# The SSD within-chunk decay exponent: engine used for the forward-direction bias add out of PSUM

A Trainium2 kernel in Tile, reviewed for correctness before it was run.

## The reference

~~~python
import math
import jax, jax.numpy as jnp
from jax import lax
import numpy as np
D_MODEL = 1024
BATCH = 1
SEQ = 512
DEPTH = 1
CTX_LEN = 256
GRID_W = 64
N_ATTN_HEADS = 16
QK_NOPE_DIM = 64
QK_ROPE_DIM = 32
V_HEAD_DIM = 64
Q_LORA_RANK = 384
KV_LORA_RANK = 256
ROPE_THETA = 10000.0
Q_BLOCK = 128
ATTN_SCALE = (QK_NOPE_DIM + QK_ROPE_DIM) ** -0.5
N_SSD_HEADS = 16
SSD_HEAD_DIM = 64
SSD_GROUPS = 2
HEADS_PER_GROUP = N_SSD_HEADS // SSD_GROUPS
SSD_STATE = 128
SSD_CONV = 5
SSD_CHUNK = 128
D_INNER = N_SSD_HEADS * SSD_HEAD_DIM
GN = SSD_GROUPS * SSD_STATE
XBC_WIDTH = D_INNER + 2 * GN
ATTN_WIDTH = N_ATTN_HEADS * V_HEAD_DIM
MIX_WIDTH = ATTN_WIDTH + D_INNER
D_FF = 2816
FFN_CONV = 3
N_MOD = 6
EPS = 1e-6
IN_SPLITS = (Q_LORA_RANK, KV_LORA_RANK, QK_ROPE_DIM, D_INNER, XBC_WIDTH, 2 * N_SSD_HEADS)
IN_WIDTH = sum(IN_SPLITS)
IN_OFFSETS = tuple(int(o) for o in np.cumsum(IN_SPLITS)[:-1])
kernel_name = "hybrid_mla_ssd_diffusion_layer"
def rms_norm(x, w):
    xf = x.astype(jnp.float32)
    y = xf * lax.rsqrt(jnp.mean(xf * xf, axis=-1, keepdims=True) + EPS)
    return (y * w.astype(jnp.float32)).astype(x.dtype)
def modulate(h, shift, scale):
    return h * (1 + scale) + shift
def in_split(h):
    return jnp.split(h, IN_OFFSETS, axis=-1)
def depthwise_conv(x, w, b):
    k = w.shape[0]
    out = lax.conv_general_dilated(
        x, w[:, None, :].astype(x.dtype), window_strides=(1,), padding=((k // 2, k // 2),),
        dimension_numbers=("NWC", "WIO", "NWC"), feature_group_count=x.shape[-1])
    return out + b
def axial_rope_tables(seq_len):
    n_rows = seq_len // GRID_W
    row = jnp.repeat(jnp.arange(n_rows), GRID_W).astype(jnp.float32)
    col = jnp.tile(jnp.arange(GRID_W), n_rows).astype(jnp.float32)
    axis_dim = QK_ROPE_DIM // 2
    inv_freq = ROPE_THETA ** (-jnp.arange(0, axis_dim, 2, dtype=jnp.float32) / axis_dim)
    ang_r = row[:, None] * inv_freq
    ang_c = col[:, None] * inv_freq
    ang = jnp.concatenate([ang_r, ang_r, ang_c, ang_c], axis=-1)
    return jnp.cos(ang), jnp.sin(ang)
def rotate_half_axial(x):
    def rh(t):
        a, b = jnp.split(t, 2, axis=-1)
        return jnp.concatenate([-b, a], axis=-1)
    xr, xc = jnp.split(x, 2, axis=-1)
    return jnp.concatenate([rh(xr), rh(xc)], axis=-1)
def apply_rope(x, cos, sin):
    xf = x.astype(jnp.float32)
    return (xf * cos + rotate_half_axial(xf) * sin).astype(x.dtype)
def mla_queries(cq, q_norm_w, w_q_up):
    b, l, _ = cq.shape
    q = (rms_norm(cq, q_norm_w) @ w_q_up).reshape(b, l, N_ATTN_HEADS, QK_NOPE_DIM + QK_ROPE_DIM)
    return q[..., :QK_NOPE_DIM], q[..., QK_NOPE_DIM:]
def mla_keys_values(ckv, kv_norm_w, w_kv_up):
    b, l, _ = ckv.shape
    kv = (rms_norm(ckv, kv_norm_w) @ w_kv_up).reshape(b, l, N_ATTN_HEADS, QK_NOPE_DIM + V_HEAD_DIM)
    return kv[..., :QK_NOPE_DIM], kv[..., QK_NOPE_DIM:]
def attend(q_nope, q_rope, k_nope, k_rope, v):
    s = (jnp.einsum("bqhd,bkhd->bhqk", q_nope, k_nope)
         + jnp.einsum("bqhr,bkr->bhqk", q_rope, k_rope)) * ATTN_SCALE
    p = jax.nn.softmax(s.astype(jnp.float32), axis=-1).astype(v.dtype)
    return jnp.einsum("bhqk,bkhd->bqhd", p, v)
def latent_attention(q_nope, q_rope, k_nope, k_rope, v):
    b, s, h, _ = q_nope.shape
    nb = s // Q_BLOCK
    def to_blocks(t):
        return jnp.moveaxis(t.reshape(b, nb, Q_BLOCK, *t.shape[2:]), 1, 0)
    out = lax.map(lambda qb: attend(qb[0], qb[1], k_nope, k_rope, v),
                  (to_blocks(q_nope), to_blocks(q_rope)))
    return jnp.moveaxis(out, 0, 1).reshape(b, s, h * V_HEAD_DIM)
def ssd_prepare(xbc, dt_raw, conv_w, conv_b, dt_bias):
    b, l, _ = xbc.shape
    xbc = jax.nn.silu(depthwise_conv(xbc, conv_w, conv_b))
    xs, bm, cm = jnp.split(xbc, [D_INNER, D_INNER + GN], axis=-1)
    xs = xs.reshape(b, l, SSD_GROUPS, HEADS_PER_GROUP, SSD_HEAD_DIM)
    bm = bm.reshape(b, l, SSD_GROUPS, SSD_STATE)
    cm = cm.reshape(b, l, SSD_GROUPS, SSD_STATE)
    dt = jax.nn.softplus(dt_raw.astype(jnp.float32).reshape(b, l, 2, SSD_GROUPS, HEADS_PER_GROUP)
                         + dt_bias.astype(jnp.float32).reshape(2, SSD_GROUPS, HEADS_PER_GROUP))
    return xs, bm, cm, dt
def segment_decay(cum):
    n = cum.shape[-1]
    diff = cum[..., :, None] - cum[..., None, :]
    mask = jnp.tril(jnp.ones((n, n), dtype=bool))
    return jnp.exp(jnp.where(mask, diff, -jnp.inf))
def ssd_states(xh, dt, A, bm, cm, init_state):
    b, l, g, e, p = xh.shape
    nc = l // SSD_CHUNK
    xd = (xh * dt[..., None]).reshape(b, nc, SSD_CHUNK, g, e, p)
    a_cum = jnp.cumsum(jnp.moveaxis((dt * A).reshape(b, nc, SSD_CHUNK, g, e), 2, -1), axis=-1)
    bc = bm.reshape(b, nc, SSD_CHUNK, g, -1)
    cc = cm.reshape(b, nc, SSD_CHUNK, g, -1)
    decay_to_end = jnp.exp(a_cum[..., -1:] - a_cum)
    chunk_states = jnp.einsum("bclgn,bcgel,bclgep->bcgepn", bc, decay_to_end, xd)
    states = jnp.concatenate([init_state[:, None], chunk_states], axis=1)
    chunk_cum = jnp.cumsum(jnp.pad(a_cum[..., -1], ((0, 0), (1, 0), (0, 0), (0, 0))), axis=1)
    decay_chunks = segment_decay(jnp.moveaxis(chunk_cum, 1, -1))
    states = jnp.einsum("bgezc,bcgepn->bzgepn", decay_chunks, states)
    return (xd, a_cum, bc, cc), states[:, :-1], states[:, -1]
def ssd_output(pieces, entering_states):
    xd, a_cum, bc, cc = pieces
    within = segment_decay(a_cum)
    cb = jnp.einsum("bclgn,bcsgn->bcgls", cc, bc)
    y_diag = jnp.einsum("bcgls,bcgels,bcsgep->bclgep", cb, within, xd)
    y_off = jnp.einsum("bclgn,bcgepn,bcgel->bclgep", cc, entering_states, jnp.exp(a_cum))
    b, nc, q, g, e, p = y_diag.shape
    return (y_diag + y_off).reshape(b, nc * q, g, e, p)
def ssd_finish(y, xs, z, d_skip, norm_w):
    b, l = y.shape[:2]
    y = y + d_skip.reshape(SSD_GROUPS, HEADS_PER_GROUP, 1) * xs
    y = y.reshape(b, l, D_INNER).astype(z.dtype)
    return rms_norm(y * jax.nn.silu(z), norm_w)
def conv_glu(h, w_up, conv_w, conv_b, w_down):
    gate, val = jnp.split(h @ w_up, 2, axis=-1)
    gate = depthwise_conv(gate, conv_w, conv_b)
    return (jax.nn.gelu(gate, approximate=False) * val) @ w_down
def setup_inputs(seed: int = 0) -> dict:
    key = jax.random.key(seed)
    ks = jax.random.split(key, 32)
    f32 = jnp.float32
    L = DEPTH
    def dense(k, shape, fan_in):
        return jax.random.normal(k, shape, f32) * fan_in ** -0.5
    def gain(k, shape):
        return 1.0 + 0.1 * jax.random.normal(k, shape, f32)
    def bias(k, shape):
        return 0.02 * jax.random.normal(k, shape, f32)
    dt0 = jnp.exp(jax.random.uniform(ks[15], (L, 2, N_SSD_HEADS), f32, math.log(1e-3), math.log(1e-1)))
    return {
        "x": jax.random.normal(ks[0], (BATCH, SEQ, D_MODEL), f32),
        "c": jax.random.normal(ks[1], (BATCH, D_MODEL), f32),
        "ctx": jax.random.normal(ks[2], (BATCH, CTX_LEN, D_MODEL), f32),
        "c_ctx": jax.random.normal(ks[3], (D_MODEL,), f32),
        "w_mod": dense(ks[4], (L, D_MODEL, N_MOD * D_MODEL), D_MODEL),
        "b_mod": bias(ks[5], (L, N_MOD * D_MODEL)),
        "mix_pre_norm": gain(ks[6], (L, D_MODEL)),
        "mix_post_norm": gain(ks[7], (L, D_MODEL)),
        "w_in": dense(ks[8], (L, D_MODEL, IN_WIDTH), D_MODEL),
        "q_norm": gain(ks[9], (L, Q_LORA_RANK)),
        "w_q_up": dense(ks[10], (L, Q_LORA_RANK, N_ATTN_HEADS * (QK_NOPE_DIM + QK_ROPE_DIM)), Q_LORA_RANK),
        "kv_norm": gain(ks[11], (L, KV_LORA_RANK)),
        "w_kv_up": dense(ks[12], (L, KV_LORA_RANK, N_ATTN_HEADS * (QK_NOPE_DIM + V_HEAD_DIM)), KV_LORA_RANK),
        "ssd_conv_w": dense(ks[13], (L, SSD_CONV, XBC_WIDTH), SSD_CONV),
        "ssd_conv_b": bias(ks[14], (L, XBC_WIDTH)),
        "ssd_a_log": jnp.log(jax.random.uniform(ks[16], (L, 2, N_SSD_HEADS), f32, 1.0, 16.0)),
        "ssd_dt_bias": dt0 + jnp.log(-jnp.expm1(-dt0)),
        "ssd_d": gain(ks[17], (L, N_SSD_HEADS)),
        "ssd_norm": gain(ks[18], (L, D_INNER)),
        "w_out": dense(ks[19], (L, MIX_WIDTH, D_MODEL), MIX_WIDTH),
        "ffn_pre_norm": gain(ks[20], (L, D_MODEL)),
        "ffn_post_norm": gain(ks[21], (L, D_MODEL)),
        "w_up": dense(ks[22], (L, D_MODEL, 2 * D_FF), D_MODEL),
        "ffn_conv_w": dense(ks[23], (L, FFN_CONV, D_FF), FFN_CONV),
        "ffn_conv_b": bias(ks[24], (L, D_FF)),
        "w_down": dense(ks[25], (L, D_FF, D_MODEL), D_FF),
    }
def reference(x, c, ctx, c_ctx, w_mod, b_mod, mix_pre_norm, mix_post_norm, w_in, q_norm, w_q_up,
              kv_norm, w_kv_up, ssd_conv_w, ssd_conv_b, ssd_a_log, ssd_dt_bias, ssd_d, ssd_norm, w_out,
              ffn_pre_norm, ffn_post_norm, w_up, ffn_conv_w, ffn_conv_b, w_down):
    bsz, seq, _ = x.shape
    cos, sin = axial_rope_tables(seq)
    cos_q, sin_q = cos[:, None, :], sin[:, None, :]
    def flip(t):
        return jnp.flip(t, axis=1)
    for l in range(DEPTH):
        last = l == DEPTH - 1
        mod_x = jnp.split((jax.nn.silu(c) @ w_mod[l] + b_mod[l])[:, None, :], N_MOD, axis=-1)
        mod_c = jnp.split((jax.nn.silu(c_ctx) @ w_mod[l] + b_mod[l])[None, None, :], N_MOD, axis=-1)
        cq_x, ckv_x, kr_x, z_x, xbc_x, dt_x = in_split(
            modulate(rms_norm(x, mix_pre_norm[l]), mod_x[0], mod_x[1]) @ w_in[l])
        cq_c, ckv_c, kr_c, z_c, xbc_c, dt_c = in_split(
            modulate(rms_norm(ctx, mix_pre_norm[l]), mod_c[0], mod_c[1]) @ w_in[l])
        q_nope_x, q_rope_x = mla_queries(cq_x, q_norm[l], w_q_up[l])
        q_rope_x = apply_rope(q_rope_x, cos_q, sin_q)
        k_nope_x, v_x = mla_keys_values(ckv_x, kv_norm[l], w_kv_up[l])
        k_rope_x = apply_rope(kr_x, cos, sin)
        k_nope_c, v_c = mla_keys_values(ckv_c, kv_norm[l], w_kv_up[l])
        attn_x = latent_attention(q_nope_x, q_rope_x,
                                  jnp.concatenate([k_nope_c, k_nope_x], axis=1),
                                  jnp.concatenate([kr_c, k_rope_x], axis=1),
                                  jnp.concatenate([v_c, v_x], axis=1))
        A = -jnp.exp(ssd_a_log[l].astype(jnp.float32)).reshape(2, SSD_GROUPS, HEADS_PER_GROUP)
        xs_x, b_x, c_x, dtv_x = ssd_prepare(xbc_x, dt_x, ssd_conv_w[l], ssd_conv_b[l], ssd_dt_bias[l])
        xs_c, b_c, c_c, dtv_c = ssd_prepare(xbc_c, dt_c, ssd_conv_w[l], ssd_conv_b[l], ssd_dt_bias[l])
        zero_state = jnp.zeros((bsz, SSD_GROUPS, HEADS_PER_GROUP, SSD_HEAD_DIM, SSD_STATE), xs_x.dtype)
        st_cf = ssd_states(xs_c, dtv_c[:, :, 0], A[0], b_c, c_c, zero_state)
        st_cb = ssd_states(flip(xs_c), flip(dtv_c[:, :, 1]), A[1], flip(b_c), flip(c_c), zero_state)
        st_xf = ssd_states(xs_x, dtv_x[:, :, 0], A[0], b_x, c_x, st_cf[2])
        st_xb = ssd_states(flip(xs_x), flip(dtv_x[:, :, 1]), A[1], flip(b_x), flip(c_x), st_cb[2])
        y_x = ssd_output(st_xf[0], st_xf[1]) + flip(ssd_output(st_xb[0], st_xb[1]))
        ssd_x = ssd_finish(y_x, xs_x, z_x, ssd_d[l], ssd_norm[l])
        mix_x = jnp.concatenate([attn_x, ssd_x], axis=-1) @ w_out[l]
        x = x + mod_x[2] * rms_norm(mix_x, mix_post_norm[l])
        if not last:
            q_nope_c, q_rope_c = mla_queries(cq_c, q_norm[l], w_q_up[l])
            attn_c = attend(q_nope_c, q_rope_c, k_nope_c, kr_c, v_c).reshape(bsz, -1, ATTN_WIDTH)
            y_c = ssd_output(st_cf[0], st_cf[1]) + flip(ssd_output(st_cb[0], st_cb[1]))
            ssd_c = ssd_finish(y_c, xs_c, z_c, ssd_d[l], ssd_norm[l])
            mix_c = jnp.concatenate([attn_c, ssd_c], axis=-1) @ w_out[l]
            ctx = ctx + mod_c[2] * rms_norm(mix_c, mix_post_norm[l])
            ffn_c = conv_glu(modulate(rms_norm(ctx, ffn_pre_norm[l]), mod_c[3], mod_c[4]),
                             w_up[l], ffn_conv_w[l], ffn_conv_b[l], w_down[l])
            ctx = ctx + mod_c[5] * rms_norm(ffn_c, ffn_post_norm[l])
        ffn_x = conv_glu(modulate(rms_norm(x, ffn_pre_norm[l]), mod_x[3], mod_x[4]),
                         w_up[l], ffn_conv_w[l], ffn_conv_b[l], w_down[l])
        x = x + mod_x[5] * rms_norm(ffn_x, ffn_post_norm[l])
    return x
_drawn_inputs = setup_inputs
def setup_inputs(seed=0):
    import zlib
    import numpy as np
    out = dict(_drawn_inputs(seed))
    spreads = {}
    factors = {'q_norm': 8.0,
     'kv_norm': 2.895,
     'ssd_conv_b': 14.63,
     'ssd_d': 27.823,
     'ffn_conv_b': 8.0,
     'ssd_norm': 2.955}
    for name, (base, spread) in spreads.items():
        noise = np.random.default_rng([zlib.crc32(name.encode()), seed]).standard_normal(out[name].shape)
        drawn = base * np.exp(spread * noise) if base else spread * noise
        out[name] = __import__('jax').numpy.asarray(drawn.astype(out[name].dtype))
    for name, factor in factors.items():
        out[name] = (out[name] * factor).astype(out[name].dtype)
    return out
~~~

## The kernel before

This version passed the check below.

Parts that the change does not touch are left out, as marked.

~~~python
import collections
import heapq
import math
from contextlib import ExitStack
import numpy as np
import concourse.bass as bass
import concourse.tile as tile
from concourse import mybir
F32 = mybir.dt.float32
F32R = mybir.dt.float32r
AF = mybir.ActivationFunctionType
ALU = mybir.AluOpType
AX = mybir.AxisListType
PSUM = bass.MemoryType.PSUM
P = 128
D = 1024
S = 512
CT = 256
T = S + CT
KD = D // P
NH = 16
NPAIR = NH // 2
NKT = T // P
NX = S // P
DFF = 2816
NF = DFF // P
EPS = 1e-6
SCALE = (64 + 32) ** -0.5
GRID_W = 64
PRM = {}
# ... lines 31 to 36 left out
NPRM = _o
CST = {}
# ... lines 39 to 42 left out
NCST = _o
def constants():
# ... lines 45 to 62 left out
    put("cos", np.tile(np.cos(ang).T, (8, 1)))
    put("sin", np.where(i[:, None] < 64, -1, 1) * np.tile(np.sin(ang).T, (8, 1)))
    put("sel", np.tile(np.eye(32), (2, 1)))
    return c
UNITS, EDGE, MARGIN = 212, 168, 2500
STEP = {1: 1, 2: 2, 3: 4, 4: 4}
ON_PE = 2, 4, 6
BLOCKS = 0, 2, 1, 4, 3, 6, 5, 7
IDLE = 22, 26, 22
WIDE = 64
PACE = 1.25
class Memory:
    def __init__(self, pool, plan=None):
        self.pool, self.plan, self.pieces, self.blocks = pool, plan, [], {}
    def get(self, at, shape, dt=F32):
        n = int(np.prod(shape[1:]))
        i = len(self.pieces)
        if self.plan is None:
            v = self.pool.tile([P, n], dt, name=f"piece{i}", tag=f"piece{i}", bufs=1)[: shape[0], :]
        else:
            (b, o), new = divmod(self.plan[i][0], 4), self.plan[i][1]
            if new:
                self.blocks[b] = self.pool.tile([P, 1024], dt, name=f"block{b}_{i}", tag=f"block{b}", bufs=1)
# ... lines 86 to 91 left out
class Banks:
    def __init__(self, pool):
        self.all = pool.tile([P, 4096], F32, name="banks", tag="banks", bufs=1)
# ... lines 95 to 109 left out
ENGINES = ("PE", "DVE", "Activation", "Pool", "SP")
WAITS = {("Activation", "Activation"): 75, ("Activation", "DVE"): 142, ("Activation", "PE"): 271, ("Activation", "Pool"): 170,
# ... lines 112 to 114 left out
AHEAD = 40000
DMA_START, DMA_WAIT, DMA_AHEAD, DMA_ALONE, RUN, FLYING, DMA_FULL, DMA_FILLS = 650, 910, 3000, 0.8, 80, 8, 600, 40000
def engine_of(x):
    return str(x.engine).split(".")[-1]
TABLE, TICK, WARM, BEGIN = 1340, 10240 / 3, 3060, 570
# ... lines 120 to 390 left out
def build(nc, tc, ctx, a, out, dbg=None, places=None):
    mm = nc.tensor.matmul
    act = nc.scalar.activation
    V, G = nc.vector, nc.gpsimd
    cp = ctx.enter_context(tc.tile_pool(name="cp", bufs=1))
    sl = Memory(ctx.enter_context(tc.tile_pool(name="sl", bufs=1)), places)
    bk = Banks(ctx.enter_context(tc.tile_pool(name="pp", bufs=1, space=PSUM)))
# ... lines 398 to 400 left out
    def c_(shape, name, dt=F32):
        return cp.tile(list(shape), dt, name=name, tag=name, bufs=1)
# ... lines 403 to 520 left out
    def modulated(k, xt, rB, pr, md, aa, hi, lo):
# ... lines 522 to 527 left out
        for h in pieces:
            V.scalar_tensor_tensor(out=xt[:, h], in0=xt[:, h], scalar=a_, in1=(rB if k else pr)[:, h], op0=ALU.mult, op1=ALU.mult)
            act(hi[:, h], xt[:, h], AF.Identity, bias=b_)
        if not k:
            pfree(pr)
# ... lines 533 to 562 left out
    gate = nc.dram_tensor("gate_rows", (2, NX, P, 512), F32, kind="Internal").ap()
# ... lines 564 to 641 left out
    def xbc(m):
# ... lines 643 to 647 left out
        for o, n in ((0, S), (S, CT))[: 2 if m < 10 else 1]:
            act(st[:, o : o + n], pm[:, o : o + n], AF.Identity, scale=cwh[:, m * 5 + 2 : m * 5 + 3], bias=cbh[:, m : m + 1])
            for j in (0, 1, 3, 4):
                d = j - 2
# ... lines 652 to 684 left out
            pm = pget("a")
            gemm_T(blk(w), KD, both(pm) if width == T else ((pm[:, :S], hxv),))
            rawt.append(t4(P, T) if width == T else t2())
            act(rawt[m], pm[:, :width], AF.Copy)
            pfree(pm)
            yield 8 if width == T else 5
        n_, nt = nm * P, width // P
        ssum = None
        for m in range(nm):
            sq = t4(P, T) if width == T else t2()
            act(sq, rawt[m], AF.Square)
            if ssum is None:
                ssum = sq
            else:
                G.tensor_tensor(out=ssum, in0=ssum, in1=sq, op=ALU.add)
        pS = pget("b")
        for i in range(nt):
            mm(pS[:, i : i + 1], lhsT=ssum[:, i * P : (i + 1) * P], rhs=ones[:, :1], start=True, stop=True)
        ss = small(f"ss{nt}", nt)
        V.tensor_scalar(out=ss, in0=pS[:, :nt], scalar1=n_ * EPS, scalar2=None, op0=ALU.add)
        pfree(pS)
        rb = pget("a")
        rows_of(rb, rsqrt(ss, nt), nt)
        yield 1
        g = c_([P, nm], "lg" + wn)
        V.tensor_scalar(out=g, in0=R(nrm, 0, nm), scalar1=math.sqrt(n_) * extra, scalar2=None, op0=ALU.mult)
        for m in range(nm):
            V.scalar_tensor_tensor(out=rawt[m], in0=rawt[m], scalar=g[:, m : m + 1], in1=rb[:, :width], op0=ALU.mult,
                                   op1=ALU.mult)
        pfree(rb)
        for m in range(nm):
            tx_ = t4(P, 2, S, dt=F32R)
            split(tx_[:, 0, :], tx_[:, 1, :], rawt[m][:, :S])
            (kvx if width == T else cq).append(tx_)
            if width == T:
                if m == 0:
                    kvc.append(t4(P, 2, 2, CT, dt=F32R))
                split(kvc[0][:, m, 0, :], kvc[0][:, m, 1, :], rawt[m][:, S:])
        yield 1
    kvx, kvc, cq = [], [], []
    for m in (10, 11):
        xbc(m)
    run(latent("wcq", 3, S, "qn", SCALE))
    hd_ = c_([P, 80], "hd")
    load(hd_, a["hd"].to_broadcast([P, 80]))
    dsk, dtb, alog = hd_[:, :16], hd_[:, 16:48], hd_[:, 48:]
    raw = t2()
    load(raw, a["wkd"])
    wkd = t4(P, KD, 2, 64, dt=F32R)
    split(wkd[:, :, 0, :], wkd[:, :, 1, :], raw.rearrange("p (k m) -> p k m", k=KD))
    pm = pget("a")
    gemm_T(lambda k, p_: wkd[:, k, :, :].rearrange("p s m -> p (s m)"), KD, both(pm), parts=((0, 0), (0, 1)))
    kdl, kd = t4(64, T), t4(64, T)
    act(kdl, pm[64:128, :T], AF.Copy)
    V.tensor_tensor(out=kd, in0=pm[:64, :T], in1=kdl, op=ALU.add)
    pfree(pm)
    for m in (8, 0, 1, 2, 3):
        xbc(m)
    xsc = lambda g, c: xs[g][c // 2][:, c % 2, :]
    pr = pget("b")
    mm(pr[:64, :S], lhsT=C("rot")[:64, :64], rhs=kd[:, :S], start=True, stop=True)
    kc, ks = t2(64, S), t2(64, S)
    V.tensor_tensor(out=kc[32:64], in0=kd[32:64, :S], in1=C("cos")[32:64], op=ALU.mult)
    V.tensor_tensor(out=ks[32:64], in0=pr[32:64, :S], in1=C("sin")[32:64], op=ALU.mult)
    pfree(pr)
    V.tensor_tensor(out=kd[32:64, :S], in0=kc[32:64], in1=ks[32:64], op=ALU.add)
    krx, krc = t4(96, 2, S, dt=F32R), t2(96, 2, CT, dt=F32R)
    for t in (krx, krc):
        G.memset(t[64:96].bitcast(F32), 0.0)
    split(krx[32:64, 0, :], krx[32:64, 1, :], kd[32:64, :S])
    split(krc[32:64, 0, :], krc[32:64, 1, :], kd[32:64, S:])
    tp = pget("b")
    for c in range(NKT):
        nc.tensor.transpose(tp[:, c * 32 : (c + 1) * 32], kd[:32, c * P : (c + 1) * P], ident[:32, :32])
    chunked = lambda t, o, n: t[:, o : o + n * 32].rearrange("p (c h) -> p c h", h=32)
    every = lambda t, n=32: t[:, :n].unsqueeze(1).to_broadcast([P, NKT, n])
    soft = t4(P, 960)
    sv, se, su, sl_, sm = (chunked(soft, 192 * n, NKT) for n in range(5))
    V.tensor_tensor(out=sv, in0=tp[:, :192].rearrange("p (c h) -> p c h", h=32), in1=every(dtb), op=ALU.add)
    pfree(tp)
    V.scalar_tensor_tensor(out=se, in0=sv, scalar=-1.0, in1=sv, op0=ALU.mult, op1=ALU.max)
    act(se, se, AF.Exp, scale=-1.0)
    V.tensor_scalar(out=su, in0=se, scalar1=1.0, scalar2=None, op0=ALU.add)
    act(sl_, su, AF.Ln)
    V.tensor_scalar(out=su, in0=su, scalar1=-1.0, scalar2=None, op0=ALU.add)
    V.tensor_scalar(out=sm, in0=su, scalar1=0.0, scalar2=None, op0=ALU.is_equal)
    V.tensor_tensor(out=sl_, in0=sl_, in1=sm, op=ALU.add)
    V.tensor_tensor(out=su, in0=su, in1=sm, op=ALU.add)
    V.reciprocal(out=su, in_=su)
    V.tensor_tensor(out=sl_, in0=sl_, in1=su, op=ALU.mult)
    V.tensor_tensor(out=sl_, in0=sl_, in1=se, op=ALU.mult)
    V.scalar_tensor_tensor(out=sl_, in0=sv, scalar=0.0, in1=sl_, op0=ALU.max, op1=ALU.add)
    V.tensor_scalar(out=sl_, in0=sl_, scalar1=1e-37, scalar2=None, op0=ALU.max)
    ssd5, ssd3 = t4(P, 960), t2()
    aF, aB, lnd, cum, nb = (chunked(ssd5, 192 * n, NKT) for n in range(5))
    sw, Dt, E = chunked(ssd3, 0, NKT), chunked(ssd3, 192, NKT), chunked(ssd3, 384, NX)
    G.memset(aF, 0.0)
    G.memset(aB, 0.0)
    act(alog, alog, AF.Exp)
    for t, o in ((aF, 0), (aB, 16)):
        V.scalar_tensor_tensor(out=t[:, :, o : o + 16], in0=sl_[:, :, o : o + 16], scalar=-1.0,
                               in1=every(alog[:, o:], 16), op0=ALU.mult, op1=ALU.mult)
    act(lnd, sl_, AF.Ln)
    fl = lambda t: t.rearrange("p c h -> p (c h)")
    pc, pt_ = pget("s"), pget("s")
    mm(pc[:, :192], lhsT=C("trif"), rhs=fl(aF), start=True, stop=False)
    mm(pc[:, :192], lhsT=C("trib"), rhs=fl(aB), start=False, stop=True)
    mm(pt_[:, :192], lhsT=ones, rhs=fl(aF), start=True, stop=False)
    mm(pt_[:, :192], lhsT=ones, rhs=fl(aB), start=False, stop=True)
    V.tensor_copy(fl(cum), pc[:, :192])
    V.tensor_tensor(out=nb, in0=lnd, in1=cum, op=ALU.subtract)
    V.tensor_tensor(out=fl(sw), in0=pt_[:, :192], in1=fl(nb), op=ALU.add)
    act(fl(sw), fl(sw), AF.Exp)
    act(fl(Dt), pt_[:, :192], AF.Exp)
    act(fl(E), fl(cum[:, :NX, :]), AF.Exp)
    pfree(pc, pt_)
    cbias = t2()
    nbd, skip = (cbias[:, o : o + 64].rearrange("p (c h) -> p c h", h=16) for o in (0, 64))
    dtb_ = sl_
    V.tensor_tensor(out=nbd, in0=nb[:, :NX, :16], in1=nb[:, :NX, 16:], op=ALU.subtract)
    chl = t2(P, S, dt=F32R)
    G.memset(chl[64:].bitcast(F32), 0.0)
    pq = pget("s")
    for c in range(NX):
        mm(pq[:32, c * P : (c + 1) * P], lhsT=aF[:, c, :], rhs=C("trif"), start=True, stop=False)
        mm(pq[:32, c * P : (c + 1) * P], lhsT=aB[:, c, :], rhs=C("trib"), start=False, stop=True)
    act(chl[:32], pq[:32], AF.Copy)
    V.tensor_tensor(out=chl[32:64], in0=pq[:32], in1=chl[:32], op=ALU.subtract)
    pfree(pq)
    dump("cum", fl(cum))
    def rest_of_in():
        for m in (9, 4, 5, 6, 7):
            if m == 6:
                yield from latent("wckv", 2, T, "kvn", 1.0)
            xbc(m)
            yield 8 if m < 10 else 5
    def bc(ap, n):
        return ap.unsqueeze(len(ap.shape)).to_broadcast(list(ap.shape) + [n])
    h8 = lambda ap: ap.rearrange("p (h q) -> p h q", h=8)
    y = []
    sooner = C("trib").bitcast(mybir.dt.int32).unsqueeze(1).to_broadcast([P, 2, P])
    cbd = c_([P, 2 * NX], "cbd")
    ysq = c_([P, 2 * NX], "ysq")
    def ssd(g):
        hd = lambda t, c, dir_: t[:, c, dir_ * 16 + g * 8 : dir_ * 16 + g * 8 + 8]
        BT, CTt = bct[g][:, 0, :], bct[g][:, 1, :]
        gs = slice(g * 512, g * 512 + 512)
        cp_ = t4(P, 2, S, dt=F32R)
        split(cp_[:, 0, :], cp_[:, 1, :], CTt)
        cbt, dg = t2(), t2()
        pcb = pget("s")
        for c in range(NX):
            mm(pcb[:, c * P : (c + 1) * P], lhsT=BT[:, c * P : (c + 1) * P], rhs=CTt[:, c * P : (c + 1) * P],
               start=True, stop=True)
        act(cbt, pcb, AF.Copy)
        pfree(pcb)
        G.tensor_tensor(out=dg.rearrange("p (c n) -> p c n", c=NX), in0=cbt.rearrange("p (c n) -> p c n", c=NX),
                        in1=ident.unsqueeze(1).to_broadcast([P, NX, P]), op=ALU.mult)
        V.reduce_sum(cbd[:, g * NX : g * NX + NX], dg.rearrange("p (c n) -> p c n", c=NX), axis=AX.X)
        for c in range(NX):
            V.scalar_tensor_tensor(out=skip[:, c, g * 8 : g * 8 + 8], in0=dtb_[:, c, g * 8 : g * 8 + 8],
                                   scalar=cbd[:, g * NX + c : g * NX + c + 1], in1=dsk[:, g * 8 : g * 8 + 8], op0=ALU.mult,
                                   op1=ALU.add)
        yield 1
        entering = [[None] * NX for _ in range(2)]
        steps = {0: [4, 5, 0, 1, 2, 3], 1: [5, 4, 3, 2, 1, 0]}
        state = [None, None]
        for n in range(6):
            for dir_ in range(2):
                c = steps[dir_][n]
                if n >= 2:
                    entering[dir_][c] = state[dir_]
                if n == 5:
                    continue
                new, xw = t2(), t2()
                G.tensor_tensor(out=h8(xw), in0=h8(xsc(g, c)), in1=bc(hd(sw, c, dir_), 64), op=ALU.mult)
                xwp = t2(P, 512, dt=F32R), t2(P, 512, dt=F32R)
                split(*xwp, xw, V)
                pS = pget("s")
                for part, (i, j) in enumerate(((0, 0), (1, 0), (0, 1))):
                    mm(pS, lhsT=bn[g][i][:, c, :], rhs=xwp[j], start=part == 0, stop=part == 2)
                if n == 0:
                    act(new, pS, AF.Copy)
                else:
                    G.tensor_tensor(out=h8(new), in0=h8(state[dir_]), in1=bc(hd(Dt, c, dir_), 64), op=ALU.mult)
                    V.tensor_tensor(out=new, in0=pS, in1=new, op=ALU.add)
                pfree(pS)
                state[dir_] = new
                yield 2.5
        for cp2 in range(2):
            M = [t4(P, 4, 256) for _ in range(2)]
            for e in range(8):
                h = g * 8 + e
                pdf = pget("s")
                for dir_ in range(2):
                    mm(pdf[:, dir_ * 256 : dir_ * 256 + 256],
                       lhsT=sel[:, dir_ * 16 + h : dir_ * 16 + h + 1].to_broadcast([P, P]),
                       rhs=chl[:, cp2 * 256 : cp2 * 256 + 256], start=True, stop=True)
                df, at = t2(P, 2, P), slice(cp2 * 256, cp2 * 256 + 256)
                for j in range(2):
                    V.tensor_scalar(out=df[:, j, :], in0=pdf[:, j * P : (j + 1) * P], scalar1=nbd[:, cp2 * 2 + j, h : h + 1],
                                    scalar2=None, op0=ALU.add)
                V.copy_predicated(df, sooner, pdf[:, 256:].rearrange("p (c n) -> p c n", c=2))
                pfree(pdf)
                for j in range(2):
                    act(df[:, j, :], df[:, j, :], AF.Exp, bias=nb[:, cp2 * 2 + j, 16 + h : 17 + h])
                G.tensor_tensor(out=M[e // 4][:, e % 4, :], in0=df.rearrange("p c n -> p (c n)"), in1=cbt[:, at], op=ALU.mult)
                yield 1.5
            for j in range(2):
                c = cp2 * 2 + j
                ya = t2()
                G.tensor_tensor(out=h8(ya), in0=h8(xsc(g, c)), in1=bc(skip[:, c, g * 8 : g * 8 + 8], 64), op=ALU.mult)
                for dir_ in range(2):
                    pO = pget("s")
                    ep = t2(P, 512, dt=F32R), t2(P, 512, dt=F32R)
                    split(*ep, entering[dir_][c], V)
                    for part, (i, j_) in enumerate(((0, 0), (1, 0), (0, 1))):
                        mm(pO, lhsT=cp_[:, i, c * P : (c + 1) * P], rhs=ep[j_], start=part == 0, stop=part == 2)
                    to = t2()
                    V.tensor_tensor(out=h8(to), in0=h8(pO), in1=bc(hd(E, c, dir_), 64), op=ALU.mult)
                    pfree(pO)
                    G.tensor_tensor(out=ya, in0=ya, in1=to, op=ALU.add)
                yield 3
                yd = pget("s")
                for e in range(8):
                    mm(yd[:, e * 64 : e * 64 + 64], lhsT=M[e // 4][:, e % 4, j * P : (j + 1) * P],
                       rhs=xsc(g, c)[:, e * 64 : e * 64 + 64], start=True, stop=True)
                V.tensor_tensor(out=ya, in0=yd, in1=ya, op=ALU.add)
                pfree(yd)
                if not g:
                    y.append(t4())
                zl = t2()
                load(zl, gate[g, c])
                G.tensor_tensor(out=y[c][:, gs], in0=zl, in1=ya, op=ALU.mult)
                act(ya, y[c][:, gs], AF.Square, accum_out=ysq[:, g * NX + c : g * NX + c + 1])
                yield 2.5
    yT = []
    def ssd_finish():
        for c in range(NX):
            V.scalar_tensor_tensor(out=ysq[:, c : c + 1], in0=ysq[:, c : c + 1], scalar=4 * D * EPS,
                                   in1=ysq[:, NX + c : NX + c + 1], op0=ALU.add, op1=ALU.add)
            r = rsqrt(ysq[:, c : c + 1], 1)
            V.tensor_scalar(out=r, in0=r, scalar1=math.sqrt(D), scalar2=None, op0=ALU.mult)
            if c % 2:
                act(y[c], y[c], AF.Copy, scale=r)
            else:
                V.tensor_scalar(out=y[c], in0=y[c], scalar1=r, scalar2=None, op0=ALU.mult)
            yield 2
        for k in range(KD):
            tp = pget("s")
            for c in range(NX):
                nc.tensor.transpose(tp[:, c * P : (c + 1) * P], y[c][:, k * P : (k + 1) * P], ident)
            if k % 2 == 0:
                yT.append(t4(P, 2, S))
            act(yT[k // 2][:, k % 2, :], tp, AF.Copy, scale=R("ssdn", k))
            pfree(tp)
            yield 1
        for k in range(KD):
            dump(f"yT{k}", yT[k // 2][:, k % 2, :])
    kvt = lambda k, p_, i: kvx[k][:, p_, i * P : (i + 1) * P] if i < NX else kvc[0][:, k, p_, (i - NX) * P : (i - NX + 1) * P]
    cqv = lambda k, p_: cq[k][:, p_, :]
    attn = []
    r32 = lambda ap: ap.bitcast(F32)
    vN, rope, ready = {}, {}, {}
    def project(hp):
        if hp % 4 == 0:
            vN[hp // 4] = vn = [t4(P, 2, 512) for _ in range(3)]
            wv = [weight(a["wv"][hp // 4, k], 512, G) for k in range(2)]
            for i in range(NKT):
                pm = pget("p")
                for k in range(2):
                    for xp, wp in ((0, 0), (0, 1), (1, 0)):
                        mm(pm, lhsT=kvt(k, xp, i), rhs=wv[k][wp], start=(k == 0 and wp == 0 and xp == 0),
                           stop=(k == 1 and xp == 1))
                act(vn[i // 2][:, i % 2, :], pm, AF.Copy)
                pfree(pm)
                yield 1.3
        if hp % 2 == 0:
            wr_ = weight(a["wqr"][hp // 2], 384, G)
            pq = pget("p")
            gemm_T(blk(wr_), 3, ((pq, cqv),))
            qr, qsn = t2(), t2()
            act(qr, pq, AF.Copy)
            for to, of in ((slice(0, 64), slice(64, 128)), (slice(64, 128), slice(0, 64))):
                V.tensor_tensor(out=qsn[to], in0=pq[of], in1=C("sin")[to], op=ALU.mult)
            pfree(pq)
            G.tensor_tensor(out=qr, in0=qr, in1=C("cos"), op=ALU.mult)
            G.tensor_tensor(out=qr, in0=qr, in1=qsn, op=ALU.add)
            rope[hp // 2] = qrs = t4(P, 2, S, dt=F32R)
            split(qrs[:, 0, :], qrs[:, 1, :], qr)
            yield 3
        qrs = rope[hp // 2]
        wq = weight(a["wqn"][hp], 384, G)
        qt = [t4(P, 2, S, dt=F32R) for _ in range(2)]
        kx = [t4(P, 2, S, dt=F32R) for _ in range(2)]
        kcj = [t2(P, 2, CT, dt=F32R) for _ in range(2)]
        pq = pget("p")
        gemm_T(blk(wq), 3, ((pq, cqv),))
        split(qt[0][:, 0, :], qt[0][:, 1, :], pq)
        pfree(pq)
        wk = weight(a["wk"][hp], 256, G)
        yield 2
        pk = pget("p")
        gemm_T(blk(wk), 2, ((pk, lambda k, p_: kvx[k][:, p_, :]),))
        split(kx[0][:, 0, :], kx[0][:, 1, :], pk)
        pfree(pk)
        pk = pget("p")
        gemm_T(blk(wk), 2, ((pk[:, :CT], lambda k, p_: kvc[0][:, k, p_, :]),))
        split(kcj[0][:, 0, :], kcj[0][:, 1, :], pk[:, :CT])
        pfree(pk)
        for t_ in (qt, kx, kcj):
            nc.sync.dma_start(out=r32(t_[1][:64]), in_=r32(t_[0][64:128]))
        for j in range(2):
            r0 = ((hp % 2) * 2 + j) * 16
            for o in range(2):
                nc.sync.dma_start(out=r32(qt[j][64 + 16 * o : 80 + 16 * o]), in_=r32(qrs[64 * o + r0 : 64 * o + r0 + 16]))
            nc.sync.dma_start(out=r32(qt[j][96:128]), in_=r32(krx[64:96]))
            nc.sync.dma_start(out=r32(kx[j][64:128]), in_=r32(krx[32:96]))
            nc.sync.dma_start(out=r32(kcj[j][64:128]), in_=r32(krc[32:96]))
        vsx, vsc = t4(P, NX, 4, 64, dt=F32R), t2(P, 2, 4, 64, dt=F32R)
        for i in range(3):
            dst = vsx[:, 2 * i : 2 * i + 2] if i < 2 else vsc
            vin = vN[hp // 4][i][:, :, (hp % 4) * P : (hp % 4 + 1) * P].rearrange("p c (s d) -> p c s d", s=2)
            act(dst[:, :, 0:4:3, :], vin, AF.Copy)
            G.tensor_tensor(out=dst[:, :, 1:3, :], in0=vin, in1=dst[:, :, 0:4:3, :], op=ALU.subtract)
        ready[hp] = list(zip(qt, kx, kcj)), (vsx, vsc)
        yield 2.5
    def scores(qkk, qi, sum_):
        q_, kx_, kc_ = qkk
        sc = pget("sc")
        ox, oc = (0, S) if bk.held[id(sc)][2][0] % 512 == 0 else (CT, 0)
        for part, (x_, y_) in enumerate(((0, 0), (0, 1), (1, 0))):
            for o, n, kk in ((ox, S, kx_), (oc, CT, kc_)):
                mm(sc[:, o : o + n], lhsT=q_[:, x_, qi * P : (qi + 1) * P], rhs=kk[:, y_, :], start=part == 0, stop=part == 2)
        nm = small("nm")
        V.reduce_max(nm, sc[:, :T], axis=AX.X, negate=True)
        pe = t4(P, T)
        act(pe, sc[:, :T], AF.Exp, bias=nm, scale=1.0, accum_out=sum_)
        pfree(sc)
        return pe, ox, oc
    def transposed(pe, ox, oc, pT, q2):
        pTh, pTl, pTc = pT
        qs_ = slice(q2 * P, (q2 + 1) * P)
        tx, tc_ = pget("t"), pget("t")
        for c in range(NKT):
            o = (c if c < NX else c - NX) * P
            s_ = (ox if c < NX else oc) + o
            nc.tensor.transpose((tx if c < NX else tc_)[:, o : o + P], pe[:, s_ : s_ + P], ident)
        tv, tw = tx.rearrange("p (c q) -> p c q", c=NX), tc_[:, :CT].rearrange("p (c q) -> p c q", c=2)
        split(pTh[:, :, qs_], pTl[:, :, qs_], tv)
        split(pTc[:, 0, :, qs_], pTc[:, 1, :, qs_], tw)
        pfree(tx, tc_)
    def weighted(po, pT, vs, j, half):
        vst = lambda c: (vs[0][:, c] if c < NX else vs[1][:, c - NX])[:, 2 * j : 2 * j + 2, :].rearrange("p s d -> p (s d)")
        for part in range(2):
            for c in range(NKT):
                rhs = pT[part][:, c, :] if c < NX else pT[2][:, part, c - NX, :]
                mm(po[:, half * 256 : half * 256 + 256], lhsT=vst(c), rhs=rhs, start=(part == 0 and c == 0),
                   stop=(part == 1 and c == NKT - 1))
    def turned(w):
        V.transpose(out=w[:, 1, :], in_=w[:, 0, :])
        return [w[b * 32 : b * 32 + 8, 1, :] for b in range(4)]
    def pair_of_heads(hp, ahead):
        if hp not in ready:
            yield from project(hp)
        heads, vs = ready.pop(hp)
        if hp % 2 == 0:
            attn.append(t4(P, 2, S))
        at = attn[hp // 2][:, hp % 2, :]
        sums, inv = t2(P, 2, 32), t2()
        G.memset(sums[:, 0, 2 * NX :], 0.0)
        back = nc.dram_tensor(f"sums_{hp}", (2 * NX, P), F32, kind="Internal").ap()
        for j in range(2):
            if j == 1 and ahead:
                yield from project(hp + 1)
            po = pget("o")
            for half in range(2):
                pT = tuple(t4(P, NX, 256, dt=F32R) for _ in range(2)) + (t4(P, 2, 2, 256, dt=F32R),)
                for q2 in range(2):
                    transposed(*scores(heads[j], half * 2 + q2, sums[:, 0, j * NX + half * 2 + q2 :][:, :1]), pT, q2)
                    yield 1.9
                weighted(po, pT, vs, j, half)
                yield 1.4
            lo_, hi_ = (slice(64, 128), slice(0, 64)) if j == 0 else (slice(0, 64), slice(64, 128))
            ol = t2()
            act(ol[hi_], po[lo_], AF.Copy)
            V.tensor_tensor(out=at[hi_], in0=po[hi_], in1=ol[hi_], op=ALU.add)
            pfree(po)
        V.reciprocal(out=sums[:, 0, : 2 * NX], in_=sums[:, 0, : 2 * NX])
        for b, piece in enumerate(turned(sums)):
            nc.sync.dma_start(out=back[:, b * 32 : b * 32 + 32], in_=piece)
        for j in range(2):
            nc.sync.dma_start(out=inv[j * 64 : j * 64 + 64],
                              in_=back[j * NX : j * NX + NX].rearrange("(o n) p -> o (n p)", o=1).to_broadcast([64, S]))
        G.tensor_tensor(out=at, in0=at, in1=inv, op=ALU.mult)
    def group_sums():
        yield from ssd(0)
        yield from ssd(1)
        yield from ssd_finish()
    def projections():
        yield from rest_of_in()
        bk.cut(a=[], b=[], s=[bank(7)], p=[bank(i) for i in range(7)])
# ... lines 1087 to 1100 left out
    held = nc.dram_tensor("held_rows", (NX, P, D), F32, kind="Internal").ap()
    scratch = nc.dram_tensor("mod_rows", (4, 8, P), F32, kind="Internal").ap()
# ... lines 1103 to 1203 left out
    def transposes(i, hn):
# ... lines 1205 to 1207 left out
        for k in range(KD):
            hi, lo, b = h2[k][:, 0, i * P : (i + 1) * P], h2[k][:, 1, i * P : (i + 1) * P], mod[:, 24 + k : 25 + k]
            act(hi, tp[:, k * P : (k + 1) * P], AF.Identity, bias=b)
            V.scalar_tensor_tensor(out=lo, in0=tp[:, k * P : (k + 1) * P], scalar=b, in1=hi, op0=ALU.add, op1=ALU.subtract)
        pfree(tp)
# ... lines 1213 to 1225 left out
    EARLY = 3
# ... lines 1227 to 1230 left out
    def gated(j, gate, other, used):
        cv = t2()
        act(cv, gate, AF.Identity, scale=R("fw", j * 3 + 1), bias=R("fb", j))
        V.scalar_tensor_tensor(out=cv[:, 1:], in0=gate[:, : S - 1], scalar=R("fw", j * 3), in1=cv[:, 1:], op0=ALU.mult,
                               op1=ALU.add)
# ... lines 1236 to 1290 left out
    PAIRS = range(NF // 2)
# ... lines 1292 to 1353 left out
    X, W, Y, Z = ([pget("a") for _ in range(2)] for _ in range(4))
# ... lines 1355 to 1431 left out
def trace(arrays, planned=None, dbg_shapes=None, **kw):
    import concourse.bacc as bacc
    nc = bacc.Bacc("TRN2", target_bir_lowering=False, num_devices=1, dynamic_dma_scratch_size=4096)
    a = {n: nc.dram_tensor(f"in_{n}_dram", v.shape, F32, kind="ExternalInput").ap() for n, v in arrays.items()}
    out = nc.dram_tensor("out_0_dram", (S, D), F32, kind="ExternalOutput").ap()
    dbg = {n: nc.dram_tensor(f"dbg_{n}", s, F32, kind="ExternalOutput").ap() for n, s in (dbg_shapes or {}).items()}
    with tile.TileContext(nc, schedule_with_timeline_sim=True, **kw) as tc, ExitStack() as ctx:
# ... lines 1439 to 1446 left out
        for order in planned[2].values():
            for i, j in zip(order, order[1:]):
                tc.add_manual_dep(real[j], real[i].name, follows, reason="planned order")
# ... lines 1450 to 1463 left out
~~~

## The change

For each head and each pair of chunks, the SSD block builds one decay matrix holding forward decays on one side of the diagonal and backward decays on the other. The forward half of `pdf` is copied out of PSUM with the per-partition offset `nbd` added, the backward half is laid over it by a predicated copy, and Exp with the bias `nb` finishes the job. The change issues the copy-with-offset as a ScalarE Identity activation with a `[P, 1]` bias, instead of a VectorE `tensor_scalar`. This takes 64 small PSUM reads off VectorE's queue and leaves the arithmetic unchanged.

~~~diff
--- before.py
+++ after.py
@@ -881,10 +881,9 @@
                        lhsT=sel[:, dir_ * 16 + h : dir_ * 16 + h + 1].to_broadcast([P, P]),
                        rhs=chl[:, cp2 * 256 : cp2 * 256 + 256], start=True, stop=True)
                 df, at = t2(P, 2, P), slice(cp2 * 256, cp2 * 256 + 256)
                 for j in range(2):
-                    V.tensor_scalar(out=df[:, j, :], in0=pdf[:, j * P : (j + 1) * P], scalar1=nbd[:, cp2 * 2 + j, h : h + 1],
-                                    scalar2=None, op0=ALU.add)
+                    act(df[:, j, :], pdf[:, j * P : (j + 1) * P], AF.Identity, bias=nbd[:, cp2 * 2 + j, h : h + 1])
                 V.copy_predicated(df, sooner, pdf[:, 256:].rearrange("p (c n) -> p c n", c=2))
                 pfree(pdf)
                 for j in range(2):
                     act(df[:, j, :], df[:, j, :], AF.Exp, bias=nb[:, cp2 * 2 + j, 16 + h : 17 + h])
~~~

## The check

The check is the build for the chip, then a run in the instruction-level simulator with its race detector on. The run must end, and the outputs must be finite and agree with the reference within bounds. The ways it can end:

A. it passes
B. a data race: two accesses to the same memory (SBUF, PSUM or DRAM) that nothing orders, a PSUM bank conflict among them
C. a semaphore race: a wait that different increments can meet, or an increment or clear that is not ordered with a wait and can change what the wait sees
D. deadlock or hang: instructions wait on each other for ever, whether the build finds the cycle, the simulator stops, or the run times out
E. NaN or inf turns up in an output or on the way
F. wrong values: finite, but they differ from the reference by more than the check allows
G. a read of memory that was never written or still holds another tile's data, or an access out of bounds
H. the build refuses the kernel: no space, an operand or instruction that the hardware rules do not allow, or a check of the builder such as low-precision accumulation
I. the chip stops the program with an error

## The review, before the run

**Extent.** The moved instruction runs for 2 groups × 2 `cp2` × 8 heads × 2 `j` = 64 trips. One instruction replaces one instruction, so the instruction count, the tiles and the PSUM requests stay as they were.

**Order on `df`.** This is the main new risk.
- Both writes of `df[:, j, :]` and the `copy_predicated` used to sit on VectorE. Now ScalarE writes both halves and VectorE overwrites part of them.
- `V.copy_predicated(df, sooner, ...)` names all of `df` as output. It therefore overlaps both ScalarE writes, and Tile must emit an ACT→DVE wait.
- Without that wait, a late Identity could overwrite the backward half.
- The following `act(df[:, j, :], df[:, j, :], AF.Exp, ...)` reads what VectorE wrote. That DVE→ACT edge existed before.
- The Pool multiply reads `df` last, and its edge from Exp is unchanged.

**Order on `pdf`.**
- `pget("s")` gives a region used for 512 fp32 columns, one whole bank. TensorE writes columns 0–255 and 256–511 with two independent `start=True` matmuls. The second clears only written-bits, so the first result stays.
- ScalarE now reads columns 0–255 and VectorE reads 256–511 of the same bank. The Trainium skill's PSUM page counts even read against read from two engines as a collision.
- The `df` overlap already holds `copy_predicated` back until both Identity reads finish. Tile also serialises same-bank accesses within the one `banks` tile.
- The next matmul into this bank must now follow a ScalarE read as well as a VectorE read. Both are recorded accesses of the same tile.

**Slot reuse.** The first writer of `df` is now ScalarE. Its wait on the slot's earlier users comes from Tile's tracking, whichever engine writes. `M`, `cbt` and `chl` are untouched.

**Operands.**
- `nbd` is a `[P, 4, 16]` view of `cbias`. The indices are `cp2 * 2 + j` ≤ 3 and `h` ≤ 15, so the slice is `[P, 1]` fp32 and in bounds.
- It is fully written by the `V.tensor_tensor(out=nbd, ...)` subtraction before `ssd` runs. `nb` is already used as a bias in the same loop, so a strided bias column read by ScalarE is proven here.
- Input `[P, 128]` from PSUM and output `[P, 128]` in SBUF match. The form equals `act(hi, tp[...], AF.Identity, bias=b)` in `transposes`, which the passing version runs.

**Numerics.** The activation computes scale × in + bias in fp32 with one rounding. With the scale left at its default, this is the same add as before. Any large forward exponent on the wrong side of the diagonal is still overwritten before Exp, so no new inf arises. By the skill's ScalarE page, cheap functions such as identity are in every table set, so alternating Identity and Exp should give no wrong-table result.

**Deadlock.**
- The chain for one head is PE → ACT Identity ×2 → DVE → ACT Exp ×2 → Pool. ScalarE's program order agrees with it, so there is no cycle inside a trip.
- With a single "s" bank, the next head's matmul needs only Identity and `copy_predicated` of this head, not a later ScalarE instruction.

**Least trusted place.** This is the planner, whose body is not shown. It packs pieces into blocks (`self.plan`, `UNITS`) and fixes each engine's order with `tc.add_manual_dep(real[j], real[i].name, ...)`.
- Moving 64 instructions changes the modelled times, hence lifetimes and packing. ScalarE takes roughly 250 ns or more each, by 172 + 128 cycles at 1.2 GHz, plus the pointer bias.
- If the plan is recomputed from the new trace, its orders follow the new dependencies. A packing that no longer fits, or an order that conflicts with slot reuse, would appear at build time as H or D.
- No shown line suggests a stored plan tied to the old engine assignment.

Chances: A 0.87, B 0.02, C 0.01, D 0.03, E 0.01, F 0.02, G 0.01, H 0.03, I 0.00.

Forecast: A.

## The result

The version passed the check. It also gave the right result on a Trainium2 chip.

## An earlier try

An earlier version of this change produced NaN or inf:

~~~text
NonfiniteError: dt.float32@banks_64_set+3456:[[4096, 128], [1, 128]]_acted has 166 nonfinite elements, 1.01318359375%
~~~

From that version to this one:

~~~diff
--- before.py
+++ after.py
@@ -793,20 +793,21 @@
     mm(pt_[:, :192], lhsT=ones, rhs=fl(aB), start=False, stop=True)
     V.tensor_copy(fl(cum), pc[:, :192])
     V.tensor_tensor(out=nb, in0=lnd, in1=cum, op=ALU.subtract)
     V.tensor_tensor(out=fl(sw), in0=pt_[:, :192], in1=fl(nb), op=ALU.add)
     act(fl(sw), fl(sw), AF.Exp)
     act(fl(Dt), pt_[:, :192], AF.Exp)
     act(fl(E), fl(cum[:, :NX, :]), AF.Exp)
     pfree(pc, pt_)
     cbias = t2()
-    skip = cbias[:, :64].rearrange("p (c h) -> p c h", h=16)
+    nbd, skip = (cbias[:, o : o + 64].rearrange("p (c h) -> p c h", h=16) for o in (0, 64))
     dtb_ = sl_
+    V.tensor_tensor(out=nbd, in0=nb[:, :NX, :16], in1=nb[:, :NX, 16:], op=ALU.subtract)
     chl = t2(P, S, dt=F32R)
     G.memset(chl[64:].bitcast(F32), 0.0)
     pq = pget("s")
     for c in range(NX):
         mm(pq[:32, c * P : (c + 1) * P], lhsT=aF[:, c, :], rhs=C("trif"), start=True, stop=False)
         mm(pq[:32, c * P : (c + 1) * P], lhsT=aB[:, c, :], rhs=C("trib"), start=False, stop=True)
     act(chl[:32], pq[:32], AF.Copy)
     V.tensor_tensor(out=chl[32:64], in0=pq[:32], in1=chl[:32], op=ALU.subtract)
     pfree(pq)
@@ -874,24 +875,24 @@
             M = [t4(P, 4, 256) for _ in range(2)]
             for e in range(8):
                 h = g * 8 + e
                 pdf = pget("s")
                 for dir_ in range(2):
                     mm(pdf[:, dir_ * 256 : dir_ * 256 + 256],
                        lhsT=sel[:, dir_ * 16 + h : dir_ * 16 + h + 1].to_broadcast([P, P]),
                        rhs=chl[:, cp2 * 256 : cp2 * 256 + 256], start=True, stop=True)
                 df, at = t2(P, 2, P), slice(cp2 * 256, cp2 * 256 + 256)
-                for dir_ in range(2):
-                    for j in range(2):
-                        v = pdf[:, dir_ * 256 + j * P : dir_ * 256 + (j + 1) * P]
-                        act(v if dir_ else df[:, j, :], v, AF.Exp, bias=hd(nb, cp2 * 2 + j, dir_)[:, e : e + 1])
+                for j in range(2):
+                    act(df[:, j, :], pdf[:, j * P : (j + 1) * P], AF.Identity, bias=nbd[:, cp2 * 2 + j, h : h + 1])
                 V.copy_predicated(df, sooner, pdf[:, 256:].rearrange("p (c n) -> p c n", c=2))
                 pfree(pdf)
+                for j in range(2):
+                    act(df[:, j, :], df[:, j, :], AF.Exp, bias=nb[:, cp2 * 2 + j, 16 + h : 17 + h])
                 G.tensor_tensor(out=M[e // 4][:, e % 4, :], in0=df.rearrange("p c n -> p (c n)"), in1=cbt[:, at], op=ALU.mult)
                 yield 1.5
             for j in range(2):
                 c = cp2 * 2 + j
                 ya = t2()
                 G.tensor_tensor(out=h8(ya), in0=h8(xsc(g, c)), in1=bc(skip[:, c, g * 8 : g * 8 + 8], 64), op=ALU.mult)
                 for dir_ in range(2):
                     pO = pget("s")
                     ep = t2(P, 512, dt=F32R), t2(P, 512, dt=F32R)
~~~

## Why

**Which activation comes first.** `nb` is `lnd` minus `cum`, so the full exponent at an entry is a difference of cumulative sums plus `lnd`. The increments in `aF` and `aB` are never positive, because they are built with `scalar=-1.0` from `sl_` and `exp(alog)`. The wanted side of the diagonal therefore decays. On the other side the difference is positive and grows with distance. fp32 Exp overflows above about 88.7, so before the `lnd` term is counted an average step of about 0.7 across 128 positions reaches that.

**What the earlier try did.** It applied Exp first, over whole 128 × 128 squares: `act(v if dir_ else df[:, j, :], v, AF.Exp, ...)`. Only afterwards did `copy_predicated` choose a side.
- The report names a region of `banks` at +3456 with 166 nonfinite elements. 166 of 128 × 128 is the printed 1.01318359375%.
- If the offset counts fp32 elements, 3456 = 6 × 512 + 384. That is column 384 of a 512-column bank.
- Column 384 is `dir_` = 1, `j` = 1 in `dir_ * 256 + j * P`, the in-place Exp of the backward half.
- Those entries may be ones the select would have discarded. The check still stops on a nonfinite value on the way.

**Why this version holds.** The forward half gets only an add: `act(df[:, j, :], ..., AF.Identity, bias=nbd[...])`. The raw backward half is then laid over it by `V.copy_predicated(df, sooner, ...)`. One Exp per `j` follows, with the backward bias `nb[:, cp2 * 2 + j, 16 + h : 17 + h]`.
- Backward entries become `pdf + nb_b`.
- Forward entries become `pdf + (nb_f - nb_b) + nb_b`, which is `pdf + nb_f` up to rounding. This is why `nbd` must be the difference `nb[:, :NX, :16]` minus `nb[:, :NX, 16:]`.
- The growing exponents are overwritten in `df`, or never copied into it, before Exp sees them.

**The engine is not the deciding point.** The version before adds with `V.tensor_scalar`, and this one with ScalarE Identity. Both pass, and both select before Exp. The earlier try takes Exp before the select, and it fails.

**Ordering.** Two ScalarE writes of `df` precede the VectorE predicated write of all of `df`, and the ScalarE Exp follows. Each step overlaps the last on the same tile, so Tile inserts the waits. The ScalarE reads of `pdf` columns 0–255 and the VectorE read of columns 256–511 fall in one tile, and the overlap on `df` orders them as well. `pfree(pdf)` comes after both.

**Small slips that would break it.**
- Moving the Exp loop above `copy_predicated` could bring overflow on the forward side, and raw exponents would be copied over exponentiated values. Not run.
- Using `nb` for the forward half in place of `nbd` would leave `nb_b` added to the forward exponent, giving wrong finite or overflowing values. Not run.
- Laying the backward half over `df` without an order after Identity would let Identity overwrite it. Not run; Tile's tracking prevents it.

**Not settled.** The actual exponents are not printed, so the overflow on the unwanted side is inferred from the signs, the count and the place. The earlier diff also adds `nbd` and moves `skip`. No run isolates the order of Exp and select alone. The planner's body is left out, so its new packing is known to work only from the pass.

## On a chip

The check counts a PSUM bank conflict as a data race, and none was reported. On a chip the hazard is ScalarE and VectorE touching one PSUM bank in the same partitions at once, which by the Trainium skill's page "PSUM — Partial Sum Buffer" ends in an error status and mostly wrong data even for two reads. The code puts the `df` overlap between those reads, and here the version also gave the right result on a Trainium2 chip, which agrees with that order for that run.

## The review in hindsight

The forecast of A was right. The deciding step was under Numerics: "Any large forward exponent on the wrong side of the diagonal is still overwritten before Exp, so no new inf arises." The earlier try failed with nonfinite values where Exp preceded the select, which points to that order, though no run isolates it.

The review covered the new cross-engine order on `df` and the two readers of one bank with quoted lines, and left the planner as the least trusted place.

One real weakness is emphasis. The select-before-Exp order got a single sentence with no magnitudes, although the code showed the signs of `aF` and `aB` and the 128-long sums. It also spoke only of the forward half. The backward half is safe for a different reason, since its unwanted entries are never copied into `df`, and the review did not say so. The earlier failure, read by its offset, was on the backward half.

## What to carry to other kernels

When a masked exponential is moved or split, check that the select comes before Exp on both halves, because the check stops on an inf even in entries that a later select would drop. If one Exp serves two selected halves, verify that the offset added beforehand is the difference of the two biases. When only the engine of an add changes, list the tile overlaps that order the new pair of engines, and the PSUM bank that they now share.
